# A change to a kernel

A Trainium2 kernel in raw Bass. Each change is traced through the code before it is run; then its result is given, and at the end why.

## The inputs

From the reference program:

~~~python
D_MODEL = 1024
BATCH = 1
SEQ = 512
DEPTH = 1
MLA_HEADS = 8
MLA_NOPE = 64
MLA_ROPE = 32
MLA_V = 64
MLA_QK = MLA_NOPE + MLA_ROPE
MLA_Q_RANK = 384
MLA_KV_RANK = 256
ROPE_THETA = 10000.0
NSA_HEADS = 8
NSA_KV_HEADS = 2
NSA_GROUP = NSA_HEADS // NSA_KV_HEADS
NSA_HEAD_DIM = 64
N_BRANCH = 3
CMP_BLOCK = 32
CMP_STRIDE = 16
CMP_HIDDEN = 128
SEL_BLOCK = 64
SEL_TOP_N = 16
WINDOW = 512
FORCE_SCORE = 1e4
REL_BUCKETS = 32
REL_MAX_DIST = 128
D_FF = 4 * D_MODEL
Q_BLOCK = 128
SEL_Q_BLOCK = 64
EPS = 1e-6
MLA_OUT = MLA_HEADS * MLA_V
NSA_OUT = NSA_HEADS * NSA_HEAD_DIM
MIX_WIDTH = MLA_OUT + NSA_OUT
IN_SPLIT_SIZES = (MLA_Q_RANK, MLA_KV_RANK, MLA_ROPE, NSA_HEADS * NSA_HEAD_DIM,
                  2 * N_BRANCH * NSA_KV_HEADS * NSA_HEAD_DIM, N_BRANCH * NSA_HEADS)
D_IN = sum(IN_SPLIT_SIZES)
kernel_name = "hymba_mla_nsa_hybrid_block"
_drawn_inputs = setup_inputs
def setup_inputs(seed: int = 0) -> dict:
    key = jax.random.key(seed)
    ks = jax.random.split(key, 21)
    L = DEPTH
    def nrm(k, shape, scale):
        return jax.random.normal(k, shape, jnp.float32) * scale
    def gain(k, shape):
        return 1.0 + 0.01 * jax.random.normal(k, shape, jnp.float32)
    return {
        "x": nrm(ks[0], (BATCH, SEQ, D_MODEL), 1.0),
        "ln1_g": gain(ks[1], (L, D_MODEL)),
        "w_in": nrm(ks[2], (L, D_MODEL, D_IN), D_MODEL ** -0.5),
        "mla_cq_norm_g": gain(ks[3], (L, MLA_Q_RANK)),
        "mla_ckv_norm_g": gain(ks[4], (L, MLA_KV_RANK)),
        "mla_w_uq": nrm(ks[5], (L, MLA_Q_RANK, MLA_HEADS * MLA_QK), MLA_Q_RANK ** -0.5),
        "mla_w_ukv": nrm(ks[6], (L, MLA_KV_RANK, MLA_HEADS * (MLA_NOPE + MLA_V)), MLA_KV_RANK ** -0.5),
        "mla_q_gain": gain(ks[7], (L, MLA_QK)),
        "mla_k_gain": gain(ks[8], (L, MLA_QK)),
        "nsa_q_gain": gain(ks[9], (L, NSA_HEAD_DIM)),
        "nsa_k_gain": gain(ks[10], (L, N_BRANCH, NSA_HEAD_DIM)),
        "nsa_cmp_pe": nrm(ks[11], (L, 2, CMP_BLOCK, NSA_HEAD_DIM), 0.1),
        "nsa_cmp_w1": nrm(ks[12], (L, 2, CMP_BLOCK * NSA_HEAD_DIM, CMP_HIDDEN), (CMP_BLOCK * NSA_HEAD_DIM) ** -0.5),
        "nsa_cmp_w2": nrm(ks[13], (L, 2, CMP_HIDDEN, NSA_HEAD_DIM), CMP_HIDDEN ** -0.5),
        "rel_bias": nrm(ks[14], (REL_BUCKETS, NSA_HEADS), 0.5),
        "grp_norm_mla": gain(ks[15], (L, MLA_OUT)),
        "grp_norm_nsa": gain(ks[16], (L, NSA_OUT)),
        "w_o": nrm(ks[17], (L, MIX_WIDTH, D_MODEL), MIX_WIDTH ** -0.5),
        "ln2_g": gain(ks[18], (L, D_MODEL)),
        "w_up": nrm(ks[19], (L, D_MODEL, D_FF), D_MODEL ** -0.5),
        "w_down": nrm(ks[20], (L, D_FF, D_MODEL), D_FF ** -0.5),
    }
def setup_inputs(seed=0):
    import zlib
    import numpy as np
    out = dict(_drawn_inputs(seed))
    spreads = {}
    factors = {'ln1_g': 4.749,
     'mla_cq_norm_g': 8.0,
     'mla_ckv_norm_g': 7.623,
     'mla_q_gain': 8.0,
     'mla_k_gain': 8.0,
     'nsa_q_gain': 8.0,
     'nsa_k_gain': 8.0,
     'grp_norm_mla': 8.0,
     'grp_norm_nsa': 8.0,
     'ln2_g': 7.643}
    for name, (base, spread) in spreads.items():
        noise = np.random.default_rng([zlib.crc32(name.encode()), seed]).standard_normal(out[name].shape)
        drawn = base * np.exp(spread * noise) if base else spread * noise
        out[name] = __import__('jax').numpy.asarray(drawn.astype(out[name].dtype))
    for name, factor in factors.items():
        out[name] = (out[name] * factor).astype(out[name].dtype)
    return out
~~~

## The kernel

This version passes the check below. Parts that the changes do not touch are left out, as marked.

~~~python
from contextlib import ExitStack
import concourse.bass as bass
import numpy as np
from concourse import mybir
F32 = mybir.dt.float32
F32R = mybir.dt.float32r
ALU = mybir.AluOpType
ACT = mybir.ActivationFunctionType
AX = mybir.AxisListType
P = 128
D_MODEL, SEQ, D_FF = 1024, 512, 4096
NT = SEQ // P
KD = D_MODEL // P
HEADS = 8
# ... lines 15 to 19 left out
NC = 32
BUCKETS, MAX_DIST = 32, 128
EPS = 1e-6
# ... lines 23 to 32 left out
BLOCK_COLS = {b: sum(n for _, n in cols) for b, cols in IN_BLOCKS.items()}
# ... lines 34 to 63 left out
FAR_LEAST = CMP_STRIDE * (NC - 1) + CMP_BLOCK - 1
# ... lines 65 to 69 left out
    def mark(self, key=0):
        self.count += self.step
        self.known[self.name, key] = self.count
        return self.sem, self.step
    def at(self, key=0):
        return self.sem, self.known.get((self.name, key), self.step)
UNITS = [("mla", t, h) for t in range(NT) for h in range(HEADS)]
# ... lines 77 to 167 left out
    return n if not paired(out_of(n)) or second_of_pair(n) else n + 1
OUT_BANK, _bank = [], 1
for _kind, _ in OUTS:
    OUT_BANK.append(1 - _bank)
    if _kind != "cmp":
        _bank = 1 - _bank
BANK_BEFORE = [max((k for k in range(m) if OUT_BANK[k] == OUT_BANK[m]), default=None) for m in range(len(OUTS))]
MIX_SQUARE, MIX_TURN, MIX_HI, MIX_LO = ({N_MLA + 29 + d: 3, N_MLA + 37 + d: 2, N_MLA + e: 1}
                                        for d, e in ((7, 57), (10, 60), (11, 61), (12, 62)))
CONST_AT, _at = {}, 0
for _name, _n in (("ident", P), ("mask", SEQ), ("rope", NT * 64), ("g_q", QK), ("g_k", QK), ("g_nq", HD), ("g_nk", 3 * HD),
                  ("pe", 2 * CMP_BLOCK // 2), ("w2", 2 * HD), ("g_grp", D_MODEL // P), ("rel", HEADS)):
    if _name == "rel":
        CONST_LOADED = _at
    CONST_AT[_name] = (_at, _n)
    _at += _n
CONST_COLS = _at
def build(nc, a, out, known):
    with ExitStack() as ctx:
        base = (nc.sbuf_base + 63) // 64 * 64
        top = [base]
        def place(name, cols, dt=F32, at=None, parts=P):
            off = top[0] if at is None else at
            if at is None:
                top[0] += cols * 4
            assert off + cols * 4 <= nc.sbuf_usable_end, (name, off)
            return nc.alloc_sbuf_tensor_at(name, [parts, cols], dt, offset=off)[:, :]
        def psum(name):
# ... lines 196 to 202 stand in the diff
        act_hi = place("act_hi", KD * SEQ, F32R).rearrange("p (k s) -> p k s", k=KD)
        act_lo = place("act_lo", KD * SEQ, F32R).rearrange("p (k s) -> p k s", k=KD)
        r_mla = top[0]
        m_q = place("m_q", NT * HEADS * P).rearrange("p (t h s) -> p t h s", t=NT, h=HEADS)
        m_k = place("m_k", HEADS * SEQ).rearrange("p (h s) -> p h s", h=HEADS)
        m_v = place("m_v", NT * HEADS * VD).rearrange("p (t n) -> p t n", t=NT)
        n_q = place("n_q", 4 * SEQ).rearrange("p (r s) -> p r s", r=4)
        r_nk = top[0]
        n_k = place("n_k", 2 * SEQ).rearrange("p (b s) -> p b s", b=2)
        n_v = place("n_v", NT * 2 * P).rearrange("p (t b n) -> p t b n", t=NT, b=2)
        r_bias = top[0]
        bias = place("bias", HEADS * SEQ).rearrange("p (h s) -> p h s", h=HEADS)
        r_bias_c = top[0]
        bias_c = place("bias_c", NT * 2 * P).rearrange("p (t g n) -> p t g n", t=NT, g=2)
        r_work = top[0]
        s_buf = place("s_buf", 2 * 512).rearrange("p (b n) -> p b n", b=2)
        p_buf = place("p_buf", 2 * 512).rearrange("p (b n) -> p b n", b=2)
        pt_buf = place("pt_buf", 2 * 512).rearrange("p (b n) -> p b n", b=2)
        raw_all = place("raw_row", 2 * 512)
        raw_row = raw_all.rearrange("p (b n) -> p b n", b=2)
        raw_cmp = raw_all.rearrange("p (t n) -> p t n", t=NT)
        square = place("square", 512)
        r_onsa = top[0]
        o_nsa = place("o_nsa", 2 * 512).rearrange("p (b n) -> p b n", b=2)
        r_mask = top[0] + 4 * CONST_AT["mask"][0]
        consts = place("consts", CONST_COLS)
        kr = place("kr", NT * ROPE).rearrange("p (t n) -> p t n", t=NT)
        gates = place("gates", NT * 24).rearrange("p (t n) -> p t n", t=NT)
        stats = place("stats", 384)
        tab_q = place("tab_q", NT * 128, at=r_onsa).rearrange("p (t n) -> p t n", t=NT)
        tab_k = place("tab_k", NT * 128, at=r_onsa + 2048).rearrange("p (t n) -> p t n", t=NT)
        o_mla = place("o_mla", NT * 512, at=r_mla).rearrange("p (t n) -> p t n", t=NT)
        gain_row = place("gain_row", D_MODEL, at=r_mla, parts=1)
        c_row = place("c_row", NT * (Q_RANK + KV_RANK), at=r_mla + 4096).rearrange("p (t n) -> p t n", t=NT)
        r_mk = r_mla + NT * HEADS * P * 4
        gain_c = place("gain_c", Q_RANK + KV_RANK, at=r_mk)
        onehot = place("onehot", VEC, at=r_mk + 2560, parts=33)
        bias_vec = place("bias_vec", VEC, at=r_mk + 2560 + VEC * 4, parts=8)
# ... lines 241 to 249 stand in the diff
        rope_t = place("rope_t", HEADS * ROPE, at=base + 12288)
# ... lines 251 to 258 stand in the diff
        kc_sq = place("kc_sq", HD, at=r_mk + 16128, parts=64)
        r_mv = r_mk + 16384
        gain_ln2 = place("gain_ln2", D_MODEL, at=r_nk)
        q_pairs = [place(f"q_pairs{i}", HEADS * P, F32R, at=r).rearrange("p (h s) -> p h s", h=HEADS)
                   for i, r in enumerate((r_mv + 4096, r_mla + 8192))]
        mix_row = place("mix_row", 2 * 512, at=r_mla + 12288).rearrange("p (b n) -> p b n", b=2)
        gate_t = place("gate_t", SEQ, at=r_bias_c, parts=24)
        o_t = place("o_t", 512, at=r_mask)
        pt_far = place("pt_far", 2 * 512, at=base).rearrange("p (b n) -> p b n", b=2)
        o_t_far = place("o_t_far", 512, at=base + 4096)
        pt_mv = place("pt_mv", 2 * 512, at=r_mv).rearrange("p (b n) -> p b n", b=2)
        z_buf = place("z_buf", 3 * 2 * 2 * N_CMP, at=r_mask + SEQ * 4).rearrange("p (a b n) -> p a b n", a=3, b=2)
        a_hi = place("a_hi", UP_HALF * SEQ, F32R, at=r_mla).rearrange("p (f s) -> p f s", f=UP_HALF)
        a_lo = place("a_lo", UP_HALF * SEQ, F32R, at=r_mla + UP_HALF * SEQ * 4).rearrange("p (f s) -> p f s", f=UP_HALF)
        relu_b = place("relu_b", 2 * 512, at=r_work).rearrange("p (b n) -> p b n", b=2)
        sq_b = place("sq_b", 2 * 512, at=r_work + 4096).rearrange("p (b n) -> p b n", b=2)
        apart_hi = place("apart_hi", 1024, F32R, at=r_mla)
        apart_lo = place("apart_lo", 1024, F32R, at=r_mla + 4096)
        def halves_of(n):
            if n == APART:
                return apart_hi, apart_lo
            m = SPLIT_AT[n] % RING
            return w_hi[:, m, :], w_lo[:, m, :]
        def const(name, parts=P):
            at, n = CONST_AT[name]
            return consts[0:parts, at:at + n]
        def group_gains(n):
            i = PIECES[n][1]
            k = 4 * (i // 4) + 2 * (i % 2)
# ... lines 288 to 295 left out
        ss_ln, rs_ln = stat(NT), stat(NT)
# ... lines 297 to 300 left out
        half_neg = stat(8)
# ... lines 302 to 305 left out
        D, T, S, O = banks[0:2], banks[2:4], banks[4:6], banks[6:8]
        TD = T + D
        x_in = [signal(f"x_in{t}", 16) for t in range(NT)]
# ... lines 309 to 317 left out
        dense_done, turned = signal("dense_done"), signal("turned")
        scores, mixed = signal("scores"), signal("mixed")
        pair_hi, pair_lo = signal("pair_hi"), signal("pair_lo")
        squares, copied, turn_hi = signal("squares"), signal("copied"), signal("turn_hi")
# ... lines 322 to 325 left out
        lows, dve_pt, o_used = signal("lows"), signal("dve_pt"), signal("o_used")
# ... lines 327 to 329 left out
        rsqrt_done, pool_step, roped = signal("rsqrt_done"), signal("pool_step"), signal("roped")
# ... lines 331 to 351 left out
        def latent_bank(t):
            return (S + O)[t]
# ... lines 354 to 365 left out
        def o_t_of(m):
            return o_t_far if OUTS[m][0] == "mla" else o_t
        def backwards(tiles):
            return tiles[:, :, ::-1]
        block = ctx.enter_context(nc.Block())
        @block.sync
        def _(sp):
            def load_x(t):
                sp.dma_start(x[:, t, :], a["x"][t * P:(t + 1) * P, :]).then_inc(*x_in[t].mark())
            sp.dma_start(gain_row, a["gain_ln1"]).then_inc(*gain1_in.mark())
            for n, (what, i, width, split) in enumerate(PIECES):
                if n < NT:
                    load_x(n)
                if n >= RAW:
                    sp.wait_ge(*raw_free(n - RAW))
                sp.dma_start(raw[:, n % RAW, 0:width], a["weights"][n, :, 0:width]).then_inc(*raw_in[n % RAW].mark(n))
                if n == X_AGAIN:
                    sp.wait_ge(*turned.at(("orow", "mla", NT - 1)))
                    for t in range(NT):
                        sp.dma_start(x[:, t, :], a["x"][t * P:(t + 1) * P, :]).then_inc(*x_back.mark(t))
                if n == 3:
                    sp.dma_start(gain_c, a["gain_c"]).then_inc(*gainc_in.mark())
                if n == 4:
                    sp.dma_start(consts[:, P:CONST_LOADED], a["consts"][:, P:]).then_inc(*consts_in.mark())
            for t in range(NT):
                for c in range(2):
                    sp.wait_ge(*y_done.at((t, c)))
                    sp.dma_start(out[t * P:(t + 1) * P, c * 512:(c + 1) * 512],
                                 x[:, t, c * 512:(c + 1) * 512]).then_inc(*y_out.mark((t, c)))
            sp.wait_ge(*y_out.at((NT - 1, 1)))
# ... lines 396 to 401 stand in the diff
            def rsqrt(key, out_, in_, width, after=None):
                pool.tensor_scalar(in_, in_, 1.0 / width, EPS, ALU.mult, ALU.add).then_inc(*pool_step.mark(("ms", key)))
                pool.wait_ge(*pool_step.at(("ms", key)))
                n = in_.shape[1]
                pool.tensor_tensor(out_, in_, half_neg[0:in_.shape[0], 0:n], ALU.pow).then_inc(*rsqrt_done.mark(key))
# ... lines 407 to 413 stand in the diff
            pool.tensor_scalar(const("g_nq"), const("g_nq"), -float(HD) ** -0.5, 1.0, ALU.mult, ALU.mult).then_inc(*pool_step.mark("gnq"))
            pool.wait_ge(*pool_step.at("gq"))
            for name, tab in (("g_q", tab_q), ("g_k", tab_k)):
                g = const(name)
                for n, lo, hi in ((0, 0, NOPE), (NOPE, NOPE, QK), (QK, NOPE + 16, QK), (QK + 16, NOPE, NOPE + 16)):
                    w = hi - lo
                    gain = g[:, lo:hi].unsqueeze(1).to_broadcast([P, NT, w])
                    if n == 0:
                        ins = pool.tensor_scalar(tab[:, :, 0:w], gain, 1.0, 1.0, ALU.mult, ALU.mult)
                    else:
                        ins = pool.tensor_tensor(tab[:, :, n:n + w], gain, rope[:, :, n - NOPE:n - NOPE + w], ALU.mult)
                ins.then_inc(*pool_step.mark(name))
            for c, (b, width) in enumerate((("cq", Q_RANK), ("ckv", KV_RANK))):
                for t in range(NT):
                    pool.wait_ge(*squares.at((b, t)))
                    rsqrt((b, t), rs_c[:, c * NT + t:c * NT + t + 1], ss_c[:, c * NT + t:c * NT + t + 1], width)
            for t in range(NT):
                ins = pool.tensor_scalar(ss_kr[:, t:t + 1], ss_kr[:, t:t + 1], QK * EPS, 1.0, ALU.add, ALU.mult)
            ins.then_inc(*pool_step.mark("kr"))
            def head_rsqrt(name, t):
                b = t % 2
                ss, rs = ss_row[:, 8 * b:8 * b + 8], rs_row[:, 8 * b:8 * b + 8]
                pool.wait_ge(*summed.at((name, t)))
                pool.tensor_tensor(rs, ss, half_neg, ALU.pow).then_inc(*rsqrt_done.mark((name, t)))
            def rotate(name, t):
                tab = tab_q if name == "uq" else tab_k
                row = qk_row[:, t % 2, :].rearrange("p (h n) -> p h n", h=HEADS)
                fin = qk_out.rearrange("p (h n) -> p h n", h=HEADS)
# ... lines 442 to 449 left out
                ins.then_inc(*pool_step.mark(("rot", name, t)))
                pool.wait_ge(*pool_step.at(("rot", name, t)))
# ... lines 452 to 458 left out
                    head_rsqrt(*QK_ROWS[i + 1])
                rotate(*key)
            pool.wait_ge(*vec_out.at())
            pool.wait_ge(*dense_done.at(("ukv", NT - 1, 1)))
            pool.dma_start(bias, bass.AP(vec_dram.tensor, 0, [[1, P], [VEC, HEADS], [1, SEQ]])).then_inc(*bias_in.mark())
            for i, key in enumerate(NORMS):
                j = i % 2
                n = 8 if key[0] == "nq" else 4
                pool.wait_ge(*summed.at(key))
                rsqrt(key, rs_row[:, 8 * j:8 * j + n], ss_row[:, 8 * j:8 * j + n], HD)
            pool.wait_ge(*mixed.at(N_MLA - 1))
            pool.memset(v_diag, 0.0)
            pool.memset(hid_v, 0.0)
            pool.memset(hid_k, 0.0)
            pool.memset(k_cmp, 0.0).then_inc(*pool_step.mark("zeros"))
            for h in range(HEADS):
                pool.dma_start(bias_ct[32 * (h % 4):32 * (h % 4) + 32, h // 4, :],
                               bass.AP(vec_dram.tensor, h * VEC + NEAR, [[CMP_STRIDE, NC], [1, SEQ]])
                               ).then_inc(*biasc_in.mark(h))
            def mix_row_of(g, t):
                pool.wait_ge(*squares.at(("mix", g, t)))
                at = g * NT + t
                rsqrt(("mix", g, t), rs_mix[:, at:at + 1], ss_mix[:, at:at + 1], 512)
                i = MIXES.index((g, t))
                if (g, t) == (1, 0):
                    return
                if i >= 2:
                    pool.wait_ge(*turned.at(("mix", *MIXES[i - 2])))
# ... lines 487 to 492 stand in the diff
                mix_row_of(0, t)
            pool.wait_ge(*dve_step.at("kc_ss"))
            rsqrt("kc", kc_rs[0:64, :], kc_ss[0:64, :], HD)
            mix_row_of(0, 3)
            for t in (3, 2):
# ... lines 498 to 504 stand in the diff
            mix_row_of(1, 0)
            ln2_rsqrt(1)
            ln2_rsqrt(0)
        @block.scalar
        def _(act):
            act.dma_start(ident, a["consts"][:, 0:P]).then_inc(*ident_in.mark())
            def split_hi(n):
                width, hi = PIECES[n][2], halves_of(n)[0]
                act.wait_ge(*raw_in[n % RAW].at(n))
                if n == APART:
                    act.wait_ge(*mix_done.at((0, NT - 1)))
                elif SPLIT_AT[n] >= RING:
                    act.wait_ge(*used_by(SPLITS[SPLIT_AT[n] - RING]))
                if PIECES[n][0] == "wo":
                    act.wait_ge(*consts_in.at())
                    for j, gain in enumerate(group_gains(n)):
                        ins = act.activation(hi[:, 512 * j:512 * j + 512], raw[:, n % RAW, 512 * j:512 * j + 512], ACT.Copy, scale=gain)
                else:
                    ins = act.activation(hi[:, 0:width], raw[:, n % RAW, 0:width], ACT.Copy)
                ins.then_inc(*hi_done.mark(n))
            def after(group):
                for n in SPLIT_AFTER.get(group, ()):
                    split_hi(n)
            def to_hi(key, dst, cols, width):
                act.wait_ge(*turned.at(key))
                src = TD[bank_of("T", key)][:, 0:cols * width].rearrange("p (k s) -> p k s", k=cols)
                if key[0] == "mix":
                    src = backwards(src)
# ... lines 533 to 541 stand in the diff
            ln1_square(0)
            split_hi(SPLITS[0])
            for t in range(1, NT):
                ln1_square(t)
                ln1_his(t - 1)
                split_hi(SPLITS[t])
            ln1_his(NT - 1)
            split_hi(SPLITS[4])
            def cq_out(t):
                key = ("cq", t)
                act.wait_ge(*dense_done.at(key))
                if t:
                    act.wait_ge(*squares.at(("cq", t - 1)))
                act.activation(square[:, 0:Q_RANK], latent_bank(t)[:, 0:Q_RANK], ACT.Square, accum_out=ss_c[:, t:t + 1]).then_inc(*squares.mark(key))
                act.activation(c_row[:, t, 0:Q_RANK], latent_bank(t)[:, 0:Q_RANK], ACT.Copy).then_inc(*copied.mark(key))
            def ckv_out(t):
                key = ("ckv", t)
                bank = latent_bank(t)
                act.wait_ge(*dense_done.at(key))
                act.wait_ge(*squares.at(("ckv", t - 1) if t else ("cq", NT - 1)))
                act.activation(square[:, KV_RANK:KV_RANK + ROPE], bank[:, KV_RANK:KV_RANK + ROPE], ACT.Square, accum_out=ss_kr[:, t:t + 1]).then_inc(*squares.mark(("kr", t)))
                act.activation(square[:, 0:KV_RANK], bank[:, 0:KV_RANK], ACT.Square, accum_out=ss_c[:, NT + t:NT + t + 1]).then_inc(*squares.mark(key))
                act.activation(kr[:, t, :], bank[:, KV_RANK:KV_RANK + ROPE], ACT.Copy).then_inc(*copied.mark(("kr", t)))
                act.activation(c_row[:, t, Q_RANK:], bank[:, 0:KV_RANK], ACT.Copy).then_inc(*copied.mark(key))
            def latent_hi(name, t):
                lo, n = (0, 3) if name == "cq" else (3, 2)
                to_hi((name, t), c_hi[:, lo:lo + n, t * P:(t + 1) * P], n, P)
            cq_out(0)
            cq_out(1)
# ... lines 571 to 593 left out
            def queries_out(t):
                act.wait_ge(*dense_done.at(("nq", t)))
                act.activation(n_q[:, :, t * P:(t + 1) * P], latent_bank(t).rearrange("p (r n) -> p r n", r=4),
                               ACT.Copy).then_inc(*copied.mark(("nq", t)))
            for i, (name, t) in enumerate(QK_ROWS):
# ... lines 599 to 607 left out
                for c in range(2):
# ... lines 609 to 611 left out
                    act.activation(sq[:, 4 * c:4 * c + 4, :], src[c][:, :, 0:n], ACT.Square).then_inc(*squares.mark((name, t, c)))
# ... lines 613 to 629 left out
            def exp_unit(n):
# ... lines 631 to 635 left out
                if kind == "cmp":
                    act.activation(p_buf[:, n % 2, 0:nk], s_buf[:, n % 2, 0:nk], ACT.Exp, scale=-1.0).then_inc(*probs.mark(n))
                else:
                    m, d = (h + 8 * out_of(n)) % 16, h + 8 * (out_of(n) % 4)
                    act.activation(p_buf[:, n % 2, 0:nk], s_buf[:, n % 2, 0:nk], ACT.Exp, scale=-1.0,
                                   bias=neg_max[:, m:m + 1], accum_out=den[:, d:d + 1]).then_inc(*probs.mark(n))
# ... lines 642 to 648 left out
            def compress_in(t):
# ... lines 650 to 653 left out
                act.activation(gates[:, t, :], bank[:, 256:280], ACT.Exp, scale=-1.0).then_inc(*copied.mark(("cmp", t)))
            def norm_in(key):
# ... lines 656 to 659 left out
                if b == "nq":
                    act.activation(square.rearrange("p (r n) -> p r n", r=4), n_q[:, :, t * P:(t + 1) * P], ACT.Square).then_inc(*squares.mark(key))
# ... lines 662 to 667 left out
                act.activation(two_b(square), src[:, :, 0, :], ACT.Square).then_inc(*squares.mark(key))
# ... lines 669 to 673 left out
            def pair_his(n):
                if n in PAIR_KEYS:
                    t = PAIR_KEYS[n]
                    cols = slice(t * P, (t + 1) * P)
                    act.wait_ge(*dense_done.at(("cmp", t)))
                    act.wait_ge(*dve_step.at(("turned", ("nkv", t))))
                    for g in range(2):
                        for half in range(2):
                            ins = act.activation(act_hi[64 * half:64 * half + 64, 4 + g:8:2, cols], n_k[64 * g:64 * g + 64, :, cols], ACT.Copy)
# ... lines 683 to 685 left out
                    dst = q_pairs[t % 2]
                    if n >= N_MLA:
                        act.wait_ge(*(mixed.at(N_MLA - 1) if t == 2 else scores.at(UNITS.index(("win", t + 2, HEADS - 1)))))
                    act.wait_ge(*dve_step.at(("turned", ("nq", t))))
                    act.activation(dst[0:64, 0:4, :], n_q[0:64, :, t * P:(t + 1) * P], ACT.Copy)
                    act.activation(dst[0:64, 4:8, :], n_q[64:128, :, t * P:(t + 1) * P], ACT.Copy)
                    act.activation(dst[64:128, 4:8, :], n_q[64:128, :, t * P:(t + 1) * P], ACT.Copy).then_inc(*pair_hi.mark(("q", t)))
            def mla_step(n):
                if n in TURN_AT:
                    for half in range(2):
                        turned_out(*TURN_AT[n], half)
                if n - 1 in NORM_AT:
                    norm_in(NORM_AT[n - 1])
                if n - 1 in ROW_END[NT:]:
                    compress_in(ROW_END.index(n - 1) - NT)
                for m in UNIT_SPLITS.get(n, ()):
                    split_hi(SPLITS[m])
            def top_taps(t):
                act.wait_ge(*turned.at(("taps", t)))
                bank = TD[bank_of("T", ("taps", t))][:, 0:2 * P].rearrange("p (j s) -> p j s", j=2)
                for i in range(2):
                    act.activation(tap_planes[0:HD, 2 * i:2 * i + 2, t * P:(t + 1) * P], bank[HD * i:HD * i + HD, :, :],
                                   ACT.Copy).then_inc(*copied.mark(("taps", t, i)))
            def mix_square(g, t):
                src = o_mla[:, t, :] if g == 0 else o_nsa[:, t % 2, :]
                i = MIXES.index((g, t))
                if i:
                    act.wait_ge(*squares.at(("mix", *MIXES[i - 1])))
# ... lines 714 to 722 stand in the diff
            last = len(UNITS)
            for n in range(last + 6):
                if n - 3 >= 0 and n - 3 < last and copied_by_act(n - 3):
                    pt_out(n - 3)
                if n - 1 >= 0 and n - 1 < last:
                    exp_unit(n - 1)
                u = n - N_MLA
                if n - 5 in LAST_PAIRED:
                    ot_out(LAST_PAIRED[n - 5])
                pair_his(n)
                if n < N_MLA:
                    mla_step(n)
                if u in (1, 3, 5, 7):
                    top_taps(u // 2)
                if u in (6, 8, 10, 12):
                    act.wait_ge(*o_used.at(("mla", u // 2 - 3)))
                    mix_square(0, u // 2 - 3)
                if u in (15, 19):
                    kv = (u - 15) // 4
                    act.wait_ge(*dve_step.at(("z", kv)))
                    act.activation(z_buf[:, 1, kv, :], z_buf[:, 0, kv, :], ACT.Exp, scale=-1.0).then_inc(*exp_small.mark(kv))
                if u - 1 in MIX_AT:
                    t = MIX_AT[u - 1]
                    to_hi(("mix", 0, t), act_hi[:, 0:4, t * P:(t + 1) * P], 4, P)
                if n in MIX_SQUARE:
                    t = MIX_SQUARE[n]
                    act.wait_ge(*o_used.at((BRANCHES[t][-1], t)))
                    mix_square(1, t)
# ... lines 751 to 783 left out
        def _(dve):
            def split_lo(n):
                width, (hi, lo) = PIECES[n][2], halves_of(n)
                dve.wait_ge(*hi_done.at(n))
                if PIECES[n][0] == "wo":
                    for j, gain in enumerate(group_gains(n)):
                        cols = slice(512 * j, 512 * j + 512)
                        ins = dve.scalar_tensor_tensor(lo[:, cols], raw[:, n % RAW, cols], gain,
                                                       hi[:, cols].bitcast(F32), ALU.mult, ALU.subtract)
# ... lines 793 to 799 left out
            def to_lo(key, dst, hi, cols):
                dve.wait_ge(*turn_hi.at(key))
                src = TD[bank_of("T", key)][:, 0:cols * P].rearrange("p (k s) -> p k s", k=cols)
# ... lines 803 to 805 left out
            def ln1_rows(t):
                dve.wait_ge(*rsqrt_done.at(("ln1", t)))
                for half in range(2):
                    cols = slice(512 * half, 512 * half + 512)
                    if t == 0:
                        dve.wait_ge(*turned.at(("gain", half)))
                    if t >= 2:
                        dve.wait_ge(*turned.at(("ln1", t - 2, half)))
                    dve.scalar_tensor_tensor(ln_row[:, t % 2, cols], x[:, t, cols], rs_ln[:, t:t + 1], D[half],
                                             ALU.mult, ALU.mult).then_inc(*scaled.mark(("ln1", t, half)))
            def ln2_rows(t):
                dve.wait_ge(*rsqrt_done.at(("ln2", t)))
                if t + 2 < NT:
                    dve.wait_ge(*turned.at(("ln2", t + 2, 1)))
                dve.scalar_tensor_tensor(ln2_row[:, t % 2, :], x[:, t, :], rs_ln[:, t:t + 1], gain_ln2, ALU.mult, ALU.mult).then_inc(*scaled.mark(("ln2", t)))
# ... lines 821 to 825 left out
            for t in range(NT):
                ln1_rows(t)
                split_lo(SPLITS[t])
                ln_lows(t, "ln1")
# ... lines 830 to 834 left out
            def latent_row(name, t):
                lo, hi, c = (0, Q_RANK, t) if name == "cq" else (Q_RANK, Q_RANK + KV_RANK, NT + t)
                dve.wait_ge(*rsqrt_done.at((name, t)))
# ... lines 838 to 865 left out
            def head_sums(name, t):
                n = QK if name == "uq" else NOPE
                dve.wait_ge(*squares.at((name, t, 1)))
# ... lines 869 to 871 left out
                if (name, t) == ("ukv", 0):
                    dve.wait_ge(*pool_step.at("kr"))
                dve.wait_ge(*dve_step.at(("ss", name, t)))
                if name == "uq":
                    dve.tensor_scalar(ss, ss, 1.0 / QK, EPS, ALU.mult, ALU.add).then_inc(*summed.mark((name, t)))
                else:
                    dve.tensor_scalar(ss, ss, ss_kr[:, t:t + 1], 1.0 / QK, ALU.add, ALU.mult).then_inc(*summed.mark((name, t)))
            def head_rows(name, t):
# ... lines 880 to 883 left out
                dve.wait_ge(*rsqrt_done.at((name, t)))
# ... lines 885 to 894 left out
                if t == 0:
                    dve.wait_ge(*pool_step.at("g_q" if name == "uq" else "g_k"))
# ... lines 897 to 912 left out
            def low_unit(n):
# ... lines 914 to 919 left out
                if kind == "cmp":
# ... lines 921 to 930 left out
                    dve.tensor_tensor(s3, s3, nm.unsqueeze(2).to_broadcast([P, HEADS, NC]), ALU.subtract).then_inc(*lows.mark(n))
                    return
                m = (h + 8 * out_of(n)) % 16
                other = const("mask")[:, SEQ - nk:] if kind == "mla" else bias[:, h, SEQ - nk:]
# ... lines 935 to 943 left out
            def out_row(kind, t):
# ... lines 945 to 955 left out
                if kind != "mla":
# ... lines 957 to 961 left out
                if paired(m) and kind != "mla":
# ... lines 963 to 965 left out
                dve.wait_ge(*(turned.at(("orow", kind, t)) if paired(m) else mixed.at(n)))
                if kind == "mla":
# ... lines 968 to 981 left out
            def nsa_sum(key):
                j = NORMS.index(key) % 2
                n = 8 if key[0] == "nq" else 4
                dve.wait_ge(*squares.at(key))
                dve.tensor_reduce(ss_row[:, 8 * j:8 * j + n], square[:, 0:n * HD].rearrange("p (h n) -> p h n", h=n),
                                  AX.X, ALU.add).then_inc(*summed.mark(key))
            def nsa_row(key):
# ... lines 989 to 994 left out
                dve.wait_ge(*rsqrt_done.at(key))
# ... lines 996 to 1031 left out
            def pair_los(n):
                if n - 1 in PAIR_KEYS:
                    t = PAIR_KEYS[n - 1]
                    cols = slice(t * P, (t + 1) * P)
                    dve.wait_ge(*pair_hi.at(("k", t)))
                    for g in range(2):
                        ps = slice(64 * g, 64 * g + 64)
                        for half in range(2):
                            ins = dve.tensor_tensor(act_lo[64 * half:64 * half + 64, 4 + g:8:2, cols], n_k[ps, :, cols],
                                                    act_hi[ps, 4 + g:8:2, cols].bitcast(F32), ALU.subtract)
                    ins.then_inc(*pair_lo.mark(("k", t)))
                if n - 1 in PAIR_QUERIES:
                    t = PAIR_QUERIES[n - 1]
                    dst = q_pairs[t % 2]
                    cols = slice(t * P, (t + 1) * P)
                    dve.wait_ge(*pair_hi.at(("q", t)))
                    dve.tensor_tensor(dst[64:128, 0:4, :], n_q[0:64, :, cols], dst[0:64, 0:4, :].bitcast(F32), ALU.subtract)
                    dve.tensor_tensor(dst[64:128, 4:8, :], n_q[64:128, :, cols], dst[64:128, 4:8, :].bitcast(F32),
                                      ALU.subtract).then_inc(*pair_lo.mark(("q", t)))
            dve.wait_ge(*pool_step.at("gnq"))
# ... lines 1052 to 1074 left out
            def compress(u):
# ... lines 1076 to 1082 left out
                if u == VC_AT:
                    dve.wait_ge(*turned.at("vc"))
                    for h in range(4):
                        ps = slice(32 * h, 32 * h + 32)
                        dve.tensor_copy(v_diag[ps, :, HD * h:HD * h + HD],
                                        S[1][0:NC, TAIL:TAIL + 2 * HD].rearrange("p (g n) -> p g n", g=2)).then_inc(*dve_step.mark(("vd", h)))
                if u == KT_AT - 1:
                    dve.wait_ge(*rsqrt_done.at("kc"))
                    dve.scalar_tensor_tensor(kc_sq, kc_row, kc_rs[0:64, :], const("g_nk", 64)[:, 0:HD], ALU.mult, ALU.mult).then_inc(*dve_step.mark("kc2"))
                if u == KT_AT:
                    dve.wait_ge(*turned.at("kcT"))
                    dve.tensor_copy(k_cmp[0:64, 0:NC], S[1][0:64, TAIL:TAIL + NC]).then_inc(*dve_step.mark("k0"))
                    dve.tensor_copy(k_cmp[64:128, NC:2 * NC], S[1][0:64, TAIL + NC:TAIL + 2 * NC]).then_inc(*dve_step.mark("k_cmp"))
# ... lines 1096 to 1120 left out
                if u in (16, 21):
# ... lines 1122 to 1128 left out
                    if kv == 0:
                        dve.wait_ge(*pool_step.at("zeros"))
                        dve.tensor_tensor(hid_k.rearrange("p (g c) -> p g c", g=2)[:, :, 0:N_CMP], z, r, ALU.mult).then_inc(*dve_step.mark("hid_k"))
                    else:
                        dve.tensor_tensor(hid_v[:, :, 0:N_CMP], z, r, ALU.mult).then_inc(*dve_step.mark("hid_v"))
# ... lines 1134 to 1144 left out
            for n in range(last + 9):
# ... lines 1146 to 1173 left out
                for t in (3, 2):
# ... lines 1175 to 1177 left out
                    if n - N_MLA == LN2_AT[t][2]:
                        ln_lows(t, "ln2")
            dve.wait_ge(*rsqrt_done.at(("mix", 1, 0)))
# ... lines 1181 to 1184 left out
            ln_lows(1, "ln2")
# ... lines 1186 to 1190 left out
            ln_lows(0, "ln2")
# ... lines 1192 to 1211 left out
        def _(pe):
# ... lines 1213 to 1241 left out
            def turn_ln(name, t, kind="T"):
                rows_ = ln_row if name == "ln1" else ln2_row
                for half in range(2):
                    if name == "ln1":
# ... lines 1246 to 1282 left out
                         (copied, ("turned", (name, t, half))))
            def latent_part(name, i, t):
                n = BLOCK_COLS[name]
                dst = latent_bank(t)[:, 0:n]
                pe.wait_ge(*turn_lo.at(("ln1", t, i // 2)))
                if name == "ckv" and i == 0:
                    pe.wait_ge(*copied.at(("cq", t)))
                h, l = piece(name, i)
                for j in range(2):
                    k = 2 * i + j
                    ins = three(dst, (act_hi[:, k, t * P:(t + 1) * P], act_lo[:, k, t * P:(t + 1) * P]), n,
                                (h[:, j * n:(j + 1) * n], l[:, j * n:(j + 1) * n]), k == 0, k == KD - 1)
                if i == 3:
                    ins.then_inc(*dense_done.mark((name, t)))
                elif t == NT - 1:
                    used(ins, name, i)
            def turn_latent(name, t):
                lo, n = (0, 3) if name == "cq" else (Q_RANK, 2)
                pe.wait_ge(*scaled.at((name, t)))
                turn((name, t), [c_row[:, t, lo + k * P:lo + (k + 1) * P] for k in range(n)], (turn_lo, (name, t)))
            def vecs():
                pair = [take("D", ("vec", j), (dve_step, f"vec{j + 2}")) for j in range(2)]
                for j in range(4):
                    lo, hi = 512 * j, min(512 * (j + 1), VEC)
                    known["bank", "T", ("vec", j)] = 2 + known["bank", "D", ("vec", j % 2)]
                    ins = pe.matmul(pair[j % 2][32 * j:32 * j + 8, 0:hi - lo], const("rel", 33), onehot[:, lo:hi], start=True, stop=True)
                ins.then_inc(*turned.mark("vec"))
            pe.wait_ge(*gain1_in.at())
            pe.wait_ge(*dve_step.at("ones"))
# ... lines 1312 to 1319 stand in the diff
            latent_part("cq", 0, 1)
            latent_part("cq", 1, 1)
            turn_ln("ln1", 2)
            latent_part("cq", 2, 0)
            latent_part("cq", 2, 1)
            for i in range(3):
                latent_part("cq", i, 2)
            turn_ln("ln1", 3)
            for t in range(3):
                latent_part("cq", 3, t)
            for i in range(4):
                latent_part("cq", i, 3)
            for i in range(4):
                for t in range(NT):
                    latent_part("ckv", i, t)
                if i == 1:
                    pe.wait_ge(*onehot_in.at("table"))
                    vecs()
                if i in (1, 2):
                    turn_latent("cq", 2 * i - 2)
                    turn_latent("cq", 2 * i - 1)
            def query_part(i, t):
                if i == 0:
                    pe.wait_ge(*copied.at(("ckv", t)))
                h, l = piece("nq", i)
                for j in range(2):
                    k = 2 * i + j
                    ins = three(latent_bank(t), (act_hi[:, k, t * P:(t + 1) * P], act_lo[:, k, t * P:(t + 1) * P]), 512,
                                (h[:, j * 512:(j + 1) * 512], l[:, j * 512:(j + 1) * 512]), k == 0, k == KD - 1)
# ... lines 1349 to 1362 left out
            def compress_tail(u):
# ... lines 1364 to 1366 left out
                if u == VC_AT:
                    pe.wait_ge(*dve_step.at("hid_v"))
                    for g in range(2):
                        ins = pe.matmul(S[1][0:NC, TAIL + g * HD:TAIL + (g + 1) * HD], hid_v[:, g, :], const("w2")[:, HD:], start=True, stop=True)
# ... lines 1371 to 1374 left out
            def score_unit(n):
# ... lines 1376 to 1385 left out
                if kind == "mla":
# ... lines 1387 to 1406 left out
            def mix_unit(n):
# ... lines 1408 to 1413 left out
                if m >= 2 and (h == 0 or kind == "cmp"):
                    k2, t2 = OUTS[BANK_BEFORE[m]]
                    pe.wait_ge(*(o_used.at((k2, t2)) if k2 in ("mla", "sel") else dve_step.at(("o", k2, t2))))
                if kind == "cmp":
                    for g in range(2):
                        ins = pe.matmul(bank[:, 256 * g:256 * g + 256], pt_of(n)[:, g * P:(g + 1) * P], v_diag[:, g, :], start=True, stop=True)
                else:
                    for j in range(t + 1):
                        v = m_v[:, j, h * VD:(h + 1) * VD] if kind == "mla" else \
# ... lines 1423 to 1425 left out
            def mix_pair(n):
# ... lines 1427 to 1431 left out
                if n == FIRST_OF[m]:
                    k2, t2 = OUTS[BANK_BEFORE[m]]
                    pe.wait_ge(*(o_used.at((k2, t2)) if k2 in ("mla", "sel") else dve_step.at(("o", k2, t2))))
                for j in range(t + 1):
                    for i in range(2):
                        h = UNITS[n + i][2]
                        v = m_v[:, j, h * VD:(h + 1) * VD] if kind == "mla" else \
# ... lines 1439 to 1441 left out
            def turn_out(m):
# ... lines 1443 to 1445 left out
                ins.then_inc(*turned.mark(("orow", *OUTS[m])))
# ... lines 1447 to 1509 left out
            def up(half, f, cols):
                dst = up_bank(half, f)[:, cols]
                h, l = piece(("up", half), f)
                for k in range(KD):
                    ws = slice(k * P, (k + 1) * P)
                    pe.matmul(dst, h[:, ws], act_hi[:, k, cols], start=k == 0, stop=False)
                    pe.matmul(dst, h[:, ws], act_lo[:, k, cols], start=False, stop=False)
                    ins = pe.matmul(dst, l[:, ws], act_hi[:, k, cols], start=False, stop=k == KD - 1)
                return ins
            last = len(UNITS)
            for n in range(last + 10):
# ... lines 1521 to 1551 left out
                for t in (3, 2):
                    if n - N_MLA == LN2_AT[t][2]:
                        turn_ln("ln2", t, kind="D")
                if n == last + 6:
                    pe.wait_ge(*turn_lo.at(("ln2", 2, 1)))
                    up(0, 0, slice(2 * P, SEQ))
                    up(0, 1, slice(2 * P, SEQ))
            turn_ln("ln2", 1)
# ... lines 1560 to 1562 left out
            pe.wait_ge(*turn_lo.at(("ln2", 1, 1)))
# ... lines 1564 to 1566 left out
            turn_ln("ln2", 0)
            up(0, 3, slice(P, SEQ))
            pe.wait_ge(*turn_lo.at(("ln2", 0, 1)))
# ... lines 1570 to 1617 left out
    return np.eye(P, dtype=np.float32), mask, rope.reshape(P, -1), onehot
def kernel(**inputs):
# ... lines 1620 to 1658 left out
    for _ in range(2):
        nc = bacc.Bacc("TRN2", target_bir_lowering=False, num_devices=1)
        ins = {k: nc.dram_tensor(k, x.shape, mybir.dt.from_np(x.dtype), kind="ExternalInput").ap() for k, x in arrays.items()}
        out = nc.dram_tensor("y", (SEQ, D_MODEL), F32, kind="ExternalOutput").ap()
        build(nc, ins, out, known)
    r = run_bass_kernel_spmd(nc, [arrays], core_ids=[0])
    return np.asarray(r.results[0]["y"]).reshape(1, SEQ, D_MODEL)
~~~

## The check

Each version is built for the chip and then run in the instruction-level simulator with its race detector on. The run must end, and the outputs must be finite and agree with the reference within bounds. A version can fail by a data race, a semaphore race, a deadlock, NaN or inf, wrong values, a read of memory that it has not written, or a refusal by the build. The simulator fills memory that was never written with NaN and refuses most reads of bytes that still belong to an earlier tile.

## Change 1, to the kernel above

~~~diff
--- before.py
+++ after.py
@@ -196,7 +196,8 @@
             return ctx.enter_context(nc.psum_tensor(name, [P, 512], F32))[:, :]
         def signal(name, step=1):
             return Signal(nc, ctx, name, known, step)
-        x = place("x", NT * D_MODEL).rearrange("p (t d) -> p t d", t=NT)
+        x_pad = place("x", NT * (D_MODEL + 4)).rearrange("p (t d) -> p t d", t=NT)
+        x, x_eps, x_square = x_pad[:, :, 0:D_MODEL], x_pad[:, :, D_MODEL:D_MODEL + 1], x_pad[:, :, 0:D_MODEL + 1]
         raw = place("raw", RAW * 1024).rearrange("p (s n) -> p s n", s=RAW)
         w_hi = place("w_hi", RING * 1024, F32R).rearrange("p (s n) -> p s n", s=RING)
         w_lo = place("w_lo", RING * 1024, F32R).rearrange("p (s n) -> p s n", s=RING)
@@ -241,9 +242,9 @@
         c_hi = place("c_hi", 5 * SEQ, F32R, at=r_bias).rearrange("p (k s) -> p k s", k=5)
         c_lo = place("c_lo", 5 * SEQ, F32R, at=r_bias + 5 * SEQ * 4).rearrange("p (k s) -> p k s", k=5)
         ln_row = place("ln_row", 2 * D_MODEL, at=r_work).rearrange("p (b n) -> p b n", b=2)
-        ln_sq = place("ln_sq", D_MODEL, at=r_work + 8192)
+        ln_sq = place("ln_sq", D_MODEL + 1, at=r_work + 8192)
         ln2_row = place("ln2_row", 2 * D_MODEL, at=r_mk).rearrange("p (b n) -> p b n", b=2)
-        ln2_sq = place("ln2_sq", D_MODEL, at=r_mk + 8192)
+        ln2_sq = place("ln2_sq", D_MODEL + 1, at=r_mk + 8192)
         qk_row = place("qk_row", 2 * HEADS * QK, at=base).rearrange("p (b n) -> p b n", b=2)
         qk_out = place("qk_out", HEADS * QK, at=base + 6144)
         qk_sq = place("qk_sq", HEADS * QK, at=base + 9216)
@@ -251,8 +252,8 @@
         nq_row = place("nq_row", 512, at=base + 13312)
         tap_planes = place("tap_planes", 6 * SEQ, at=r_mk).rearrange("p (j s) -> p j s", j=6)
         bias_ct = tap_planes[:, 4:6, :]
-        v_diag = place("v_diag", 2 * 256, at=r_mk + 12288).rearrange("p (g n) -> p g n", g=2)
-        hid_v = place("hid_v", 2 * NC, at=r_mk + 14336).rearrange("p (g c) -> p g c", g=2)
+        v_diag = place("v_diag", 2 * 256, at=r_mk + 12800).rearrange("p (g n) -> p g n", g=2)
+        hid_v = place("hid_v", 2 * NC, at=r_mk + 14848).rearrange("p (g c) -> p g c", g=2)
         k_cmp = place("k_cmp", 2 * NC, at=r_mk + 15360)
         hid_k = place("hid_k", 2 * NC, at=r_mk + 15616)
         kc_row = place("kc_row", HD, at=r_mk + 15872, parts=64)
@@ -396,6 +397,7 @@
         @block.gpsimd
         def _(pool):
             pool.memset(half_neg, -0.5).then_inc(*pool_step.mark("half"))
+            pool.memset(x_eps, (D_MODEL * EPS) ** 0.5).then_inc(*pool_step.mark("eps"))
             pool.memset(consts[0:33, CONST_AT["rel"][0]:CONST_AT["rel"][0] + 8], MASKED).then_inc(*pool_step.mark("rel0"))
             pool.wait_ge(*pool_step.at("rel0"))
             pool.dma_start(const("rel", 32), a["rel_bias"]).then_inc(*onehot_in.mark("rel"))
@@ -407,7 +409,7 @@
             pool.wait_ge(*pool_step.at("half"))
             for t in range(NT):
                 pool.wait_ge(*squares.at(("ln1", t)))
-                rsqrt(("ln1", t), rs_ln[:, t:t + 1], ss_ln[:, t:t + 1], D_MODEL)
+                pool.tensor_tensor(rs_ln[:, t:t + 1], ss_ln[:, t:t + 1], half_neg[:, 0:1], ALU.pow).then_inc(*rsqrt_done.mark(("ln1", t)))
             pool.dma_start(onehot, a["onehot"]).then_inc(*onehot_in.mark("table"))
             pool.wait_ge(*consts_in.at())
             pool.tensor_scalar(const("g_q"), const("g_q"), -float(QK) ** -0.5, 1.0, ALU.mult, ALU.mult).then_inc(*pool_step.mark("gq"))
@@ -487,6 +489,8 @@
                 pool.wait_ge(*rsqrt_done.at(("mix", g, t)))
                 src = o_mla[:, t, :] if g == 0 else o_nsa[:, t % 2, :]
                 pool.tensor_scalar(mix_row[:, i % 2, :], src, rs_mix[:, at:at + 1], 1.0, ALU.mult, ALU.mult).then_inc(*mix_done.mark((g, t)))
+            pool.wait_ge(*turned.at(("orow", "mla", NT - 1)))
+            pool.memset(x_eps, (D_MODEL * EPS) ** 0.5).then_inc(*pool_step.mark("eps again"))
             pool.wait_ge(*pair_lo.at(("k", NT - 1)))
             pool.dma_start(gain_ln2, a["gain_ln2"]).then_inc(*gain2_in.mark())
             for t in range(3):
@@ -498,7 +502,7 @@
                 mix_row_of(1, t)
             def ln2_rsqrt(t):
                 pool.wait_ge(*squares.at(("ln2", t)))
-                rsqrt(("ln2", t), rs_ln[:, t:t + 1], ss_ln[:, t:t + 1], D_MODEL)
+                pool.tensor_tensor(rs_ln[:, t:t + 1], ss_ln[:, t:t + 1], half_neg[:, 0:1], ALU.pow).then_inc(*rsqrt_done.mark(("ln2", t)))
             ln2_rsqrt(3)
             mix_row_of(1, 1)
             ln2_rsqrt(2)
@@ -533,9 +537,11 @@
                 act.activation(dst, src, ACT.Copy).then_inc(*turn_hi.mark(key))
             def ln1_square(t):
                 act.wait_ge(*x_in[t].at())
+                if t == 0:
+                    act.wait_ge(*pool_step.at("eps"))
                 if t:
                     act.wait_ge(*squares.at(("ln1", t - 1)))
-                act.activation(ln_sq, x[:, t, :], ACT.Square, accum_out=ss_ln[:, t:t + 1]).then_inc(*squares.mark(("ln1", t)))
+                act.activation(ln_sq, x_square[:, t, :], ACT.Square, scale=D_MODEL ** -0.5, accum_out=ss_ln[:, t:t + 1]).then_inc(*squares.mark(("ln1", t)))
             def ln1_his(t):
                 for half in range(2):
                     to_hi(("ln1", t, half), act_hi[:, 4 * half:4 * half + 4, t * P:(t + 1) * P], 4, P)
@@ -714,9 +720,11 @@
                 act.activation(square, src, ACT.Square, accum_out=ss_mix[:, g * NT + t:g * NT + t + 1]).then_inc(*squares.mark(("mix", g, t)))
             def ln_square(t):
                 act.wait_ge(*x2_done.at((1, t, 1)))
+                if t == NT - 1:
+                    act.wait_ge(*pool_step.at("eps again"))
                 if t < NT - 1:
                     act.wait_ge(*squares.at(("ln2", t + 1)))
-                act.activation(ln2_sq, x[:, t, :], ACT.Square, accum_out=ss_ln[:, t:t + 1]).then_inc(*squares.mark(("ln2", t)))
+                act.activation(ln2_sq, x_square[:, t, :], ACT.Square, scale=D_MODEL ** -0.5, accum_out=ss_ln[:, t:t + 1]).then_inc(*squares.mark(("ln2", t)))
             def ln_his(t):
                 for half in range(2):
                     to_hi(("ln2", t, half), act_hi[:, 4 * half:4 * half + 4, t * P:(t + 1) * P], 4, P)
@@ -1312,8 +1320,14 @@
             for half in range(2):
                 bank = take("D", ("gain", half), (scaled, ("ln1", NT - 1, half)))
                 pe.matmul(bank, ones, gain_row[:, 512 * half:512 * half + 512], start=True, stop=True).then_inc(*turned.mark(("gain", half)))
+            def run_up(cols):
+                pe.matmul(latent_bank(NT - 1)[:, 0:cols], x[:, 0, 0:P], x[:, 0, 0:cols], start=True, stop=True)
+            pe.wait_ge(*x_in[0].at())
+            run_up(256)
+            run_up(256)
             pe.wait_ge(*ident_in.at())
             turn_ln("ln1", 0)
+            run_up(384)
             latent_part("cq", 0, 0)
             turn_ln("ln1", 1)
             latent_part("cq", 1, 0)
~~~

### Trace

**1. Diff inventory.**
- `x` becomes `x_pad`, with 1028 columns per tile. Views are `x` (0:1024), `x_eps` (column 1024) and `x_square` (0:1025).
- `ln_sq` and `ln2_sq` grow to 1025 columns.
- `v_diag` moves to r_mk+12800 and `hid_v` to r_mk+14848.
- Pool: memset of `x_eps`, mark "eps".
- Pool: the ln1 `rsqrt` becomes a single `pow`.
- Pool: second memset after `turned.at(("orow","mla",3))`, mark "eps again".
- Pool: the ln2 `rsqrt` becomes a single `pow`.
- ACT: `ln1_square` waits on "eps", reads `x_square` and uses `scale=D_MODEL ** -0.5`.
- ACT: `ln_square` does the same, waiting on "eps again" at t = 3.
- PE: wait on `x_in[0]`, then `run_up(256)` twice; `run_up(384)` comes after `turn_ln("ln1", 0)`. All write `latent_bank(3)`.

**2. Layout of x.** Old size is 4·1024·4 = 16384 bytes and new size is 4·1028·4 = 16448, a growth of 64 bytes, so every later offset keeps its 64-byte alignment. `RAW`, `RING` and the usable end are left out, so the total cannot be formed. The `x_eps` cells lie at base + 4096, 8208, 12320 and 16432. The loads write `x[:, t, :]`, which is 1024 columns and misses those cells. Each DMA still has one 4096-byte run per partition.

**3. Arithmetic.** The memset value is (1024·1e-6)^0.5 = 0.032. Square with scale 1/32 gives (0.032/32)² = 1e-6, which is EPS. The other 1024 elements give sum(x²)/1024. `ss_ln` therefore holds mean + EPS, and `pow` with -0.5 gives what the old `tensor_scalar` plus `pow` gave. The input and output of each activation both have 1025 elements. ScalarE computes func(scale·in + bias), so scale enters before the square as required.

**4. First write of x_eps.** Could ACT read column 1024 before the memset? Pool marks "half" = 1, "eps" = 2, "rel0" = 3. `ln1_square(0)` has `act.wait_ge(*pool_step.at("eps"))`, value 2. The GpSimd queue is FIFO per core, and an increment comes at completion over all eight cores. The first memset has no later partner that could replace it: "rel0" is a third increment behind both. The one memset covers all four tiles, and tiles 1 to 3 follow tile 0 on ACT, so each value is defined. No cycle arises, since the memset waits on nothing.

**5. Overlays that destroy x_eps.** `qk_row` covers base to +6144, `qk_out` to +9216, `qk_sq` to +12288, `rope_t` to +13312, and `nq_row` 13312 to 15360. `pt_far` ends at +4096 and `o_t_far` covers 4096 to 6144. So cells 0, 1 and 2 are overwritten by `qk_row`/`o_t_far`, `qk_out` and `rope_t`; cell 3 is untouched. A rewrite is needed, and it exists. Does it come after the last overlay user? The last is `o_t_far`, read by PE for mla tile 3, whose transposes mark `turned(("orow","mla",3))`. Pool waits on exactly that, the same event SP uses before reloading x. The rotation buffers belong to projections that precede the MLA units feeding that row.

**6. Second read.** `ln_square(3)` waits on "eps again"; tiles 2, 1 and 0 follow it on ACT through `squares.at(("ln2", t + 1))`. The x columns are guarded by `x2_done`. The x_back DMA and the memset may run together, but touch disjoint bytes: tile t's data ends at 4112t + 4096, where its cell begins.

**7. Deadlock by the new Pool wait?** Before it, Pool has issued "zeros", the `bias_ct` DMAs and the `bias` DMA, and waited on `mixed.at(N_MLA - 1)`. After it come `gain_ln2` and the mix rows. Does PE need `mix_done` before turning mla tile 3? The PE loop is left out. ACT shows `mix_square(0, 0)` at u = 6 and `mix_square(0, 3)` at u = 12, the latter after `o_used(("mla",3))`. The turn of tile 3 needs only the mla mixes and their output copy; the z, kc and v_diag consumers come later, around u = 15 and up. No printed line puts a Pool product from behind the wait in front of that turn.

**8. ln_sq growth.** It spans r_work + 8192 to 12292. `pt_buf` ends at 12288, so the last 4 bytes fall in `raw_row`. That row is filled only after the layernorm products have passed through PE, which depends on `squares`, Pool's `pow` and the DVE rows. The junk column is never read, and the chain orders the two writes.

**9. ln2_sq and the moved tiles.** `ln2_sq` spans r_mk + 8192 to 12292. The old `v_diag` at 12288 would have been hit. Now `v_diag` is 12800 to 14848, `hid_v` 14848 + 256 = 15104, `k_cmp` starts at 15360 and `hid_k` at 15616. `tap_planes` ends at 12288. All lie inside `m_k`'s 16384 bytes, and Pool zeroes them after `mixed.at(N_MLA - 1)`, when the mla scores are finished. All their uses go by name, so they move together. The later `a_hi` overlay already depends on the up projection, which needs every ln2 row, hence every `squares(("ln2", t))`.

**10. Removed waits.** The two `("ms", key)` waits guarded Pool's in-place write of `ss_ln`. That write is gone; `pow` reads ACT's `ss_ln` after `squares.at`. `half_neg` is covered by `pool_step.at("half")`. `half_neg[:, 0:1]` is [128,1], matching both other operands. The two-pass `known` table renumbers the marks.

**11. run_up.** `latent_bank(3)` = (S+O)[3] = `O[1]`. Stationary is x[:,0,0:128]; moving is 256 or 384 fp32 columns, under 512, all in one bank. `x_in[0]` is waited for in full (16), so the operands are written. No engine reads that bank before `dense_done(("cq",3))`. `latent_part("cq", 0, 3)` is later on PE with start at k == 0, which clears the written-bits and overwrites; matmuls complete in order. The read of x is finished before any overlay on base, since its writers follow later PE products. Products are finite and unused.

**12. Weighing.** No fault is found. The riskiest new access is ACT's ln2 read of `x_eps` after the overlays; `pool.wait_ge(*turned.at(("orow", "mla", NT - 1)))` with ACT's wait on "eps again" closes it. Residual doubt is the unseen PE order around that wait and the unsummed 64 bytes. The forecast is that the version will pass.

Verdict before the run: it passes the check (chance of passing: 88 in 100).

### Result

The version passed the check. It also gave the right result on a Trainium2 chip.

## Why change 1 passed

A near version failed with a data race:

~~~text
RaceCondition: Single-core race (core 0)
WRITE(ln2_sq_86) without proper synchronization with prior op READ(v_diag_93) which is PE instruction #1562, but this WRITE is only synchronized with PE instructions through #1559.
Prior Instruction I-5680 :  PE Matmult wait:S[o_used]>=11 out=[dt.float32@bank6_set:[[512, 128], [1, 256]]] in=[dt.float32@v_diag_93_set:[[512, 128], [1, 256]], dt.float32@pt_mv_107_set:[[1024, 128], [1, 128]]] start_tensor_calc=True stop_tensor_calc=True tile_size=(128, 128) tile_position=(0, 0) 
[cut]
~~~

From that version to this one:

~~~diff
--- before.py
+++ after.py
@@ -253,6 +253,6 @@
         tap_planes = place("tap_planes", 6 * SEQ, at=r_mk).rearrange("p (j s) -> p j s", j=6)
         bias_ct = tap_planes[:, 4:6, :]
-        v_diag = place("v_diag", 2 * 256, at=r_mk + 12288).rearrange("p (g n) -> p g n", g=2)
-        hid_v = place("hid_v", 2 * NC, at=r_mk + 14336).rearrange("p (g c) -> p g c", g=2)
+        v_diag = place("v_diag", 2 * 256, at=r_mk + 12800).rearrange("p (g n) -> p g n", g=2)
+        hid_v = place("hid_v", 2 * NC, at=r_mk + 14848).rearrange("p (g c) -> p g c", g=2)
         k_cmp = place("k_cmp", 2 * NC, at=r_mk + 15360)
         hid_k = place("hid_k", 2 * NC, at=r_mk + 15616)
~~~

The place most likely to break is the last float of the wider square buffer. `ln2_sq = place("ln2_sq", D_MODEL + 1, at=r_mk + 8192)` covers 1025 · 4 = 4100 bytes, so it ends at r_mk + 12292. The near version keeps `v_diag` at `r_mk + 12288`, so the 4 bytes 12288 to 12292 belong to both.

The message names that pair: a write of `ln2_sq` against a PE read of `v_diag`, instruction #1562, with the writer synchronized with PE only through #1559. The printed writer of `ln2_sq` is ScalarE's `ln_square`. Its printed waits, such as `x2_done`, do not cover this compressed-branch matmul (`v_diag[:, g, :]` in `mix_unit`). Which tile's square raced is not shown.

With 1024 columns the buffer ended exactly at 12288, so the kernel before the change needed no order between the two. Here `at=r_mk + 12800` restores disjointness. `v_diag` takes 2048 bytes and ends at 14848, where `hid_v` starts; that ends at 15104, below `k_cmp` at 15360. `tap_planes` ends at 12288.

The deciding rule comes from the code's byte ranges and the message: for one engine's write against another engine's read in SBUF, aliased bytes need an ordering, disjoint bytes do not. The other new risk, the overwritten `x_eps` cells, is closed by the second memset and the wait on "eps again".

The trace in hindsight. The forecast was right. Step 9 decided it: "The old `v_diag` at 12288 would have been hit", with ends 12292, 14848 and 15104, all of which recount. It did not examine whether an ordering would have protected the old place; the near run shows none did. Steps 5, 7 and 8 rested in part on left-out rotation, PE-loop and raw-row lines; the pass settles the deadlock doubt of step 7, the unsummed 64 bytes of step 2, and in the simulator the order doubts of steps 5 and 8. The separate run on a chip gave the right result.

To carry over. When a buffer placed at a fixed offset grows by even one column, recompute its end in bytes against every tile placed after it, and where they touch, look for a wait or an explicit drain that orders the later tile's writes after the earlier tile's last accesses, whichever of the two comes later; if their uses interleave, move them apart.
